# A change to a kernel

A Trainium2 kernel in Tile. Each change is traced through the code before it is run; then its result is given, and at the end why.

## The inputs

From the reference program:

~~~python
D_MODEL = 1024
BATCH = 1
SEQ = 512
DEPTH = 2
N_MIXERS = 2
N_CONV = (DEPTH + 1) // 2
N_ATTN = DEPTH // 2
CONV_WIDTH = 31
N_HEADS = 8
HEAD_DIM = D_MODEL // (2 * N_HEADS)
V_DIM = 2 * HEAD_DIM
Q_BLOCK = 128
NUM_BUCKETS = 32
MAX_EXACT = NUM_BUCKETS // 2
MAX_DISTANCE = 128
D_FF = int(math.ceil(8 * D_MODEL / 3 / 256) * 256)
PLE_DIM = 256
EPS = 1e-6
kernel_name = "hybrid_conformer_diffattn_trunk"
_drawn_inputs = setup_inputs
def setup_inputs(seed: int = 0) -> dict:
    key = jax.random.key(seed)
    ks = iter(jax.random.split(key, 64))
    f32 = jnp.float32
    def nrm(shape, scale):
        return jax.random.normal(next(ks), shape, f32) * scale
    def gain(shape):
        return 1.0 + nrm(shape, 0.05)
    D = D_MODEL
    return {
        "x": nrm((BATCH, SEQ, D), 1.0),
        "p": nrm((DEPTH, BATCH, SEQ, PLE_DIM), 1.0),
        "conv_norm_g": gain((N_CONV, D)),
        "conv_w_pw1": nrm((N_CONV, D, 2 * D), D ** -0.5),
        "conv_b_pw1": nrm((N_CONV, 2 * D), 0.02),
        "conv_dw_w": nrm((N_CONV, CONV_WIDTH, D), CONV_WIDTH ** -0.5),
        "conv_dw_b": nrm((N_CONV, D), 0.02),
        "conv_ln_g": gain((N_CONV, D)),
        "conv_ln_b": nrm((N_CONV, D), 0.02),
        "conv_w_pw2": nrm((N_CONV, D, D), D ** -0.5),
        "conv_b_pw2": nrm((N_CONV, D), 0.02),
        "attn_norm_g": gain((N_ATTN, D)),
        "attn_w_qkv": nrm((N_ATTN, D, 3 * D), D ** -0.5),
        "attn_q_norm_g": gain((N_ATTN, HEAD_DIM)),
        "attn_k_norm_g": gain((N_ATTN, HEAD_DIM)),
        "attn_lambda_q1": nrm((N_ATTN, HEAD_DIM), 0.1),
        "attn_lambda_k1": nrm((N_ATTN, HEAD_DIM), 0.1),
        "attn_lambda_q2": nrm((N_ATTN, HEAD_DIM), 0.1),
        "attn_lambda_k2": nrm((N_ATTN, HEAD_DIM), 0.1),
        "attn_sub_norm_g": gain((N_ATTN, V_DIM)),
        "attn_w_o": nrm((N_ATTN, D, D), D ** -0.5),
        "rel_bias": nrm((NUM_BUCKETS, N_HEADS), 0.5),
        "ffn_norm_g": gain((DEPTH, D)),
        "ffn_w_gate": nrm((DEPTH, D, D_FF), D ** -0.5),
        "ffn_w_up": nrm((DEPTH, D, D_FF), D ** -0.5),
        "ffn_w_down": nrm((DEPTH, D_FF, D), D_FF ** -0.5),
        "ple_norm_g": gain((DEPTH, D)),
        "ple_w_gate": nrm((DEPTH, D, D), D ** -0.5),
        "ple_w_proj": nrm((DEPTH, PLE_DIM, D), PLE_DIM ** -0.5),
    }
def setup_inputs(seed=0):
    import zlib
    import numpy as np
    out = dict(_drawn_inputs(seed))
    spreads = {}
    factors = {'conv_b_pw1': 3.077,
     'conv_ln_b': 3.371,
     'attn_q_norm_g': 3.123,
     'attn_k_norm_g': 3.233,
     'attn_lambda_k1': 2.939,
     'attn_lambda_k2': 4.573,
     'attn_sub_norm_g': 2.749,
     'ple_norm_g': 5.69}
    for name, (base, spread) in spreads.items():
        noise = np.random.default_rng([zlib.crc32(name.encode()), seed]).standard_normal(out[name].shape)
        drawn = base * np.exp(spread * noise) if base else spread * noise
        out[name] = __import__('jax').numpy.asarray(drawn.astype(out[name].dtype))
    for name, factor in factors.items():
        out[name] = (out[name] * factor).astype(out[name].dtype)
    return out
~~~

## The kernel

This version passes the check below.

~~~python
import math
from contextlib import ExitStack
import numpy as np
import concourse.bass as bass
import concourse.tile as tile
from concourse import mybir
from concourse._compat import with_exitstack
from concourse.masks import make_identity
F32 = mybir.dt.float32
F32R = mybir.dt.float32r
AF = mybir.ActivationFunctionType
ALU = mybir.AluOpType
AX = mybir.AxisListType
PSUM = bass.MemoryType.PSUM
DRAM = bass.MemoryType.DRAM
P = 128
S = 512
D = 1024
NC = D // P
NH = 8
DH = 64
KW = 31
DFF = 2816
FC = DFF // P
PARTS = [(0, 8), (8, 8), (16, 6)]
EPS = 1e-6
LAMBDA_INIT = 0.8 - 0.6 * math.exp(-0.3 * 1)
NEG = -1.0e30
RW = 640
VEC = {}
_at = 0
for _n, _c in (
    ("conv_g", 8), ("b_pw1", 16), ("dw_b", 8), ("ln_g", 8), ("ln_b", 8), ("b_pw2", 8),
    ("attn_g", 8), ("ffn_g0", 8), ("ffn_g1", 8), ("ple_g0", 8), ("ple_g1", 8),
    ("sub_g", 1), ("q_g", 1), ("k_g", 1), ("dw_w", 8 * KW),
):
    VEC[_n] = (_at, _c)
    _at += _c
NV = _at
N_PW1, N_PROJ, N_PW2, N_PLE, N_V, N_QK, N_WO = 16, 2, 8, 8, 8, 16, 8
N_FFN = sum(2 * n + NC for _, n in PARTS)
PE_TAPS = (0, 5, 5, 6, 6, 6, 8, 14)
POOL_TAPS = (12, 11, 11, 11, 11, 11, 10, 6)
@with_exitstack
def trunk(ctx, tc, xT, pT, wts, vec, rel, onehot, lamv, out):
    nc = tc.nc
    V, A, G, T = nc.vector, nc.scalar, nc.gpsimd, nc.tensor
    pool = ctx.enter_context(tc.tile_pool(name="sb", bufs=1))
    psum = ctx.enter_context(tc.tile_pool(name="ps", bufs=1, space=PSUM))
    dram = ctx.enter_context(tc.tile_pool(name="dr", bufs=1, space=DRAM))
    uid = [0]
    def sb(shape, tag, bufs, dt=F32):
        uid[0] += 1
        return pool.tile(shape, dt, tag=tag, name=f"{tag}_{uid[0]}", bufs=bufs)
    def ps(tag, bufs, shape=(P, S)):
        uid[0] += 1
        return psum.tile(list(shape), F32, tag=tag, name=f"{tag}_{uid[0]}", bufs=bufs)
    mm = lambda: ps("mm", 4)
    sc = lambda: ps("sc", 2)
    tp = lambda: ps("tp", 2)
    wk = lambda dt=F32, shape=(P, S): sb(list(shape), "wk", 4, dt)
    big = lambda dt=F32, shape=(P, S): sb(list(shape), "big", 5, dt)
    f = lambda ap: ap.bitcast(F32)
    vt = sb([P, NV], "vec", 1)
    NVA = VEC["dw_w"][0]
    nc.scalar.dma_start(vt[:, :NVA], vec[:, :NVA])
    def col(name, i=0):
        a, _ = VEC[name]
        return vt[:, a + i : a + i + 1]
    ident = sb([P, P], "ident", 1)
    make_identity(nc, ident)
    ones = sb([P, P], "ones", 1)
    V.memset(ones, 1.0)
    mhalf = sb([P, 8], "mhalf", 1)
    V.memset(mhalf, -0.5)
    wnext = [0]
    def weight(n=1024, pieces=1, between=()):
        i = wnext[0]
        wnext[0] += 1
        raw = sb([P, 1024], "wraw", 2)
        hi = sb([P, 1024], "whi", 4, F32R)
        lo = sb([P, 1024], "wlo", 4, F32R)
        for k in range(pieces):
            cut = slice(k * n // pieces, (k + 1) * n // pieces)
            nc.sync.dma_start(raw[:, cut], wts[i, :, cut])
            if k < len(between):
                between[k]()
            A.copy(hi[:, cut], raw[:, cut])
            V.tensor_tensor(lo[:, cut], raw[:, cut], f(hi[:, cut]), ALU.subtract)
        return hi, lo
    def mm3(acc, a, b, first, last):
        (ah, al), (bh, bl) = a, b
        T.matmul(acc, al, bh, start=first, stop=False)
        T.matmul(acc, ah, bl, start=False, stop=False)
        T.matmul(acc, ah, bh, start=False, stop=last)
    def wpart(w, k):
        return tuple(t[:, k * P : (k + 1) * P] for t in w)
    def both(t):
        return t[0], t[1]
    h = [sb([P, S], f"h{c}", 1) for c in range(NC)]
    def split_scaled(src, scale, hi, lo):
        A.activation(hi, src, AF.Copy, scale=scale)
        V.scalar_tensor_tensor(lo, src, scale, f(hi), ALU.mult, ALU.subtract)
    class Norm:
        def __init__(self, g, acc_engine=None):
            self.g, self.u, self.acc = g, [], sb([P, S], "acc", 1)
            self.eng = acc_engine or G
        def chunk(self, c):
            hi = sb([P, S], f"A{2 * c}", 1, F32R)
            lo = sb([P, S], f"A{2 * c + 1}", 1, F32R)
            split_scaled(h[c], col(self.g, c), hi, lo)
            self.u.append((hi, lo))
            if c == 0:
                A.activation(self.acc, h[c], AF.Square)
            else:
                sq = wk()
                A.activation(sq, h[c], AF.Square)
                self.eng.tensor_tensor(self.acc, self.acc, sq, ALU.add)
        def columns(self):
            t = tp()
            for b in range(4):
                T.matmul(t[:, b : b + 1], self.acc[:, b * P : (b + 1) * P], ones[:, 0:1], start=True, stop=True)
            return rsqrt_cols(t[:, 0:4], 4, 1.0 / D)
        def rows(self):
            r = sb([P, S], "rb", 1)
            A.copy(r, to_rows(self.columns()))
            return r
    def rsqrt_cols(src, n, inv):
        v = sb([P, 8], "v8", 2)
        V.tensor_scalar(v[:, :n], src, inv, EPS, ALU.mult, ALU.add)
        r = sb([P, 8], "r8", 2)
        G.tensor_tensor(r[:, :n], v[:, :n], mhalf[:, :n], ALU.pow)
        return r[:, :n]
    def to_rows(r):
        dg = wk()
        V.tensor_tensor(
            dg.rearrange("p (b t) -> p b t", b=4),
            ident.unsqueeze(1).to_broadcast([P, 4, P]),
            r.unsqueeze(2).to_broadcast([P, 4, P]),
            ALU.mult,
        )
        t = tp()
        T.matmul(t, ones, dg, start=True, stop=True)
        return t
    norm = Norm("conv_g", V)
    def load(c):
        return lambda: nc.sync.dma_start(h[c], xT[c])
    w0 = weight(pieces=2, between=(load(0),))
    norm.chunk(0)
    w1 = weight(pieces=2, between=(load(1), load(2)))
    pairs = [(w1, w0)]
    for c in range(3, NC):
        load(c)()
    nc.sync.dma_start(vt[:, NVA:], vec[:, NVA:])
    for c in range(1, NC):
        norm.chunk(c)
    NPE = max(PE_TAPS)
    dwh = sb([P, NC, NPE], "dwh", 1, F32R)
    dwl = sb([P, NC, NPE], "dwl", 1, F32R)
    dww = vt[:, VEC["dw_w"][0] : VEC["dw_w"][0] + NC * KW].rearrange("p (c j) -> p c j", c=NC)[:, :, 0:NPE]
    A.copy(dwh, dww)
    V.tensor_tensor(dwl, dww, f(dwh), ALU.subtract)
    def pfeatures(layer):
        raw = sb([P, 1024], "C0", 2)
        nc.scalar.dma_start(raw, pT[layer])
        hi, lo = sb([P, 1024], "C1", 2, F32R), sb([P, 1024], "C2", 2, F32R)
        A.copy(hi, raw)
        V.tensor_tensor(lo, raw, f(hi), ALU.subtract)
        return hi, lo
    def project(ph, m, w, o):
        acc = mm()
        for k in range(2):
            mm3(
                acc,
                wpart(w, 2 * (m % 4) + k),
                tuple(t[:, k * S : (k + 1) * S] for t in ph),
                k == 0,
                k == 1,
            )
        A.copy(o, acc)
        return o
    y = []
    PAD = KW - 1
    ups = {}
    accs = {}
    dgs = [0]
    rb = None
    tmean = None
    def half(w):
        acc = mm()
        for k in range(NC):
            mm3(acc, wpart(w, k), norm.u[k], k == 0, k == NC - 1)
        return acc
    def wt(c, j):
        return col("dw_w", c * KW + j)
    def pe_taps(c):
        up = ups[c]
        acc = accs[c] = sc()
        if not PE_TAPS[c]:
            return
        uh = sb([P, S + PAD], "wth", 2, F32R)
        ul = sb([P, S + PAD], "wtl", 2, F32R)
        A.copy(uh, up)
        V.tensor_tensor(ul, up, f(uh), ALU.subtract)
        for j in range(PE_TAPS[c]):
            if j % 2 == 0:
                dg = sb([P, 4, P], f"D{dgs[0] % 8}", 1, F32R)
                dgs[0] += 1
            dh, dl = dg[:, j % 2 * 2], dg[:, j % 2 * 2 + 1]
            A.activation(dh, ident, AF.Copy, scale=f(dwh[:, c, j : j + 1]))
            A.activation(dl, ident, AF.Copy, scale=f(dwl[:, c, j : j + 1]))
            mm3(
                acc, (dh, dl), (uh[:, j : j + S], ul[:, j : j + S]),
                j == 0, j == PE_TAPS[c] - 1,
            )
    def other_taps(c):
        up, acc = ups[c], accs[c]
        tap = lambda j: up[:, j : j + S]
        a, b = PE_TAPS[c], PE_TAPS[c] + POOL_TAPS[c]
        pacc = wk()
        for j in range(a, b):
            if j == a:
                A.activation(pacc, tap(j), AF.Identity, scale=wt(c, j), bias=col("dw_b", c))
            else:
                pr = big()
                A.activation(pr, tap(j), AF.Copy, scale=wt(c, j))
                G.tensor_tensor(pacc, pacc, pr, ALU.add)
        if not a:
            V.tensor_scalar(acc, tap(b), wt(c, b), None, ALU.mult)
            b += 1
        for j in range(b, KW):
            V.scalar_tensor_tensor(acc, tap(j), wt(c, j), acc, ALU.mult, ALU.add)
        yc = sb([P, S], f"B{c}", 1)
        V.tensor_tensor(yc, acc, pacc, ALU.add)
        y.append(yc)
    def mean(c):
        T.matmul(tmean, ones, y[c], start=(c == 0), stop=(c == NC - 1))
    for c in range(NC):
        wa, wg = pairs[c]
        if c == 0:
            pg, pa = half(wg), half(wa)
            rb = norm.rows()
            tmean = tp()
        if c + 1 < NC:
            pairs.append((weight(), weight())[::-1])
        if c > 0:
            pg = half(wg)
            pe_taps(c - 1)
            pa = half(wa)
        tg, ta = big(), big()
        V.tensor_tensor(tg, pg, rb, ALU.mult)
        A.activation(tg, tg, AF.Sigmoid, bias=col("b_pw1", 8 + c))
        V.tensor_tensor(ta, pa, rb, ALU.mult)
        up = ups[c] = sb([P, S + PAD], f"C{c % 4}", 2)
        G.memset(up[:, :PAD], 0.0)
        V.scalar_tensor_tensor(up[:, PAD:], ta, col("b_pw1", c), tg, ALU.add, ALU.mult)
        if c > 0:
            other_taps(c - 1)
        if c > 1:
            mean(c - 2)
    pe_taps(NC - 1)
    mean(NC - 2)
    other_taps(NC - 1)
    mean(NC - 1)
    tvar = sc()
    for c in range(NC):
        V.scalar_tensor_tensor(y[c], tmean, -1.0 / D, y[c], ALU.mult, ALU.add)
        sq = wk()
        A.activation(sq, y[c], AF.Square)
        T.matmul(tvar, ones, sq, start=(c == 0), stop=(c == NC - 1))
    vs = sb([P, 8], "v8", 2)
    junk = wk()
    for b in range(4):
        V.tensor_tensor_reduce(
            out=junk[:, b * P : (b + 1) * P], in0=tvar[:, b * P : (b + 1) * P], in1=ident,
            scale=1.0, scalar=0.0, op0=ALU.mult, op1=ALU.add, accum_out=vs[:, b : b + 1],
        )
    lrow = to_rows(rsqrt_cols(vs[:, 0:4], 4, 1.0 / D))
    pp = []
    scr1 = dram.tile([NC, P, S], F32, tag="pp1", name="pp1")
    for layer in range(2):
        ph = pfeatures(layer)
        for m in range(NC):
            if m % 4 == 0:
                w = weight()
            if layer == 0:
                pp.append(project(ph, m, w, sb([P, S], f"D{m}", 1)))
            else:
                nc.scalar.dma_start(scr1[m], project(ph, m, w, big()))
    z = []
    for c in range(NC):
        V.tensor_tensor(y[c], y[c], lrow, ALU.mult)
        A.activation(y[c], y[c], AF.Silu, scale=col("ln_g", c), bias=col("ln_b", c))
        hi = sb([P, S], f"A{2 * c}", 1, F32R)
        lo = sb([P, S], f"A{2 * c + 1}", 1, F32R)
        A.copy(hi, y[c])
        V.tensor_tensor(lo, y[c], f(hi), ALU.subtract)
        z.append((hi, lo))
    def linear(n_in, src, consume, group0=1):
        m = 0
        while m < NC:
            g = group0 if m == 0 else 1
            ws = [weight(n_in * P) for _ in range(g)]
            accs = [mm() for _ in range(g)]
            for k in range(n_in):
                for w_, a_ in zip(ws, accs):
                    mm3(a_, wpart(w_, k), src[k], k == 0, k == n_in - 1)
            for i in range(g):
                consume(m + i, accs[i])
            m += g
    norm = Norm("ffn_g0")
    def add_conv(m, acc):
        V.scalar_tensor_tensor(h[m], acc, col("b_pw2", m), h[m], ALU.add, ALU.add)
        norm.chunk(m)
    linear(NC, z, add_conv, 3)
    def ffn(norm, after):
        rb = None
        for at, (f0, n) in enumerate(PARTS):
            hid = []
            for i in range(n):
                wg, wu = weight(), weight()
                pg, pu = mm(), mm()
                for k in range(NC):
                    mm3(pg, wpart(wg, k), norm.u[k], k == 0, k == NC - 1)
                for k in range(NC):
                    mm3(pu, wpart(wu, k), norm.u[k], k == 0, k == NC - 1)
                if rb is None:
                    rb = norm.rows()
                tg, tu = big(), big()
                V.tensor_tensor(tg, pg, rb, ALU.mult)
                A.activation(tg, tg, AF.Silu)
                V.tensor_tensor(tu, pu, rb, ALU.mult)
                V.tensor_tensor(tu, tu, tg, ALU.mult)
                hl = sb([P, 2, S], f"B{i}", 1, F32R)
                A.copy(hl[:, 0], tu)
                V.tensor_tensor(hl[:, 1], tu, f(hl[:, 0]), ALU.subtract)
                hid.append((hl[:, 0], hl[:, 1]))
            def add(m, acc):
                V.tensor_tensor(h[m], acc, h[m], ALU.add)
                if at == len(PARTS) - 1:
                    after.chunk(m)
            linear(n, hid, add, 2)
    def ple(norm, pp, after):
        rb = []
        def gate(m, acc):
            if not rb:
                rb.append(norm.rows())
            t = big()
            V.tensor_tensor(t, acc, rb[0], ALU.mult)
            A.activation(t, t, AF.Sigmoid)
            V.tensor_tensor(t, t, pp[m], ALU.mult)
            V.tensor_tensor(h[m], h[m], t, ALU.add)
            after(m)
        linear(NC, norm.u, gate)
    n2 = Norm("ple_g0")
    ffn(norm, n2)
    norm = Norm("attn_g")
    ple(n2, pp, norm.chunk)
    rl = sb([33, NH], "rl", 1)
    V.memset(rl, 1.0)
    nc.scalar.dma_start(rl[0:32, :], rel)
    oh = sb([33, RW], "C0", 2)
    nc.scalar.dma_start(oh, onehot)
    brow = sb([NH, RW], "C1", 2)
    for k in range(2):
        t = tp()
        T.matmul(t[0:NH, 0 : RW // 2], rl, oh[:, k * (RW // 2) : (k + 1) * (RW // 2)], start=True, stop=True)
        V.tensor_copy(brow[:, k * (RW // 2) : (k + 1) * (RW // 2)], t[0:NH, 0 : RW // 2])
    scr = dram.tile([NH, RW], F32, tag="scr", name="scr")
    nc.scalar.dma_start(scr, brow)
    def bias(hd):
        b = sb([P, S], "bias", 2)
        nc.scalar.dma_start(b, bass.AP(scr.tensor, scr.offset + hd * RW, [[1, P], [1, S]]))
        return b
    lv = wk(F32, (P, 4, DH))
    nc.scalar.dma_start(lv, bass.AP(lamv.tensor, lamv.offset, [[0, P], [DH, 4], [1, DH]]))
    V.tensor_tensor(lv[:, 0:2], lv[:, 0:2], lv[:, 2:4], ALU.mult)
    lam = sb([P, 4], "lam", 1)
    V.tensor_reduce(out=lam[:, 0:2], in_=lv[:, 0:2], op=ALU.add, axis=AX.X)
    A.activation(lam[:, 0:2], lam[:, 0:2], AF.Exp)
    V.tensor_tensor(lam[:, 2:3], lam[:, 1:2], lam[:, 0:1], ALU.subtract)
    V.tensor_scalar(lam[:, 3:4], lam[:, 2:3], -LAMBDA_INIT, None, ALU.add)
    mlam = lam[:, 3:4]
    gains = sb([P, 2], "gains", 1)
    V.tensor_scalar(gains[:, 0:1], col("q_g"), float(DH) ** -0.5, None, ALU.mult)
    V.tensor_scalar(gains[:, 1:2], col("sub_g"), 1.0 - LAMBDA_INIT, None, ALU.mult)
    u = norm.u
    rcol = [None]
    def slab():
        ws = [weight() for _ in range(4)]
        return [
            tuple(t[:, j * S : (j + 1) * S] for t in ws[k])
            for k in range(4)
            for j in range(2)
        ]
    def tokens(ws, tb):
        acc = mm()
        for k in range(NC):
            a = tuple(t[:, tb * P : (tb + 1) * P] for t in u[k])
            mm3(acc, a, ws[k], k == 0, k == NC - 1)
        if rcol[0] is None:
            r = sb([P, 4], "rcol", 1)
            V.tensor_copy(r, norm.columns())
            rcol[0] = r
        return acc, rcol[0][:, tb : tb + 1]
    val = {}
    for s in range(2):
        ws = slab()
        for tb in range(4):
            acc, r = tokens(ws, tb)
            vt_ = sb([P, 4, 2, P], f"B{4 * s + tb}", 1, F32R)
            a3 = acc.rearrange("p (h d) -> p h d", h=4)
            A.activation(vt_[:, :, 0, :], a3, AF.Copy, scale=r)
            V.scalar_tensor_tensor(vt_[:, :, 1, :], a3, r, f(vt_[:, :, 0, :]), ALU.mult, ALU.subtract)
            for i in range(4):
                val[4 * s + i, tb] = vt_[:, i].rearrange("p a d -> p (a d)")
    qk = {}
    def unit(pair, ws, tb):
        if tb == 0:
            qk[pair] = [sb([P, 2, S], f"C{i}", 2, F32R) for i in range(4)]
        acc, r = tokens(ws, tb)
        q = big()
        A.activation(q, acc, AF.Copy, scale=r)
        sq = wk()
        G.tensor_tensor(sq, q, q, ALU.mult)
        ss = sb([P, 8], "v8", 2)
        V.tensor_reduce(out=ss, in_=sq.rearrange("p (g d) -> p g d", g=8), op=ALU.add, axis=AX.X)
        rs = rsqrt_cols(ss, 8, 1.0 / DH)
        q3 = q.rearrange("p (g d) -> p g d", g=8)
        G.tensor_tensor(q3, q3, rs.unsqueeze(2).to_broadcast([P, 8, DH]), ALU.mult)
        return pair, tb, q
    def unit_end(pair, tb, q):
        qh, ql, kh, kl = qk[pair]
        t = tp()
        for i in range(4):
            T.transpose(t[:, i * P : (i + 1) * P], q[:, i * P : (i + 1) * P], ident)
        t4 = t.rearrange("p (h c t) -> p h c t", h=2, c=2)
        for c, g, hi, lo in ((0, gains[:, 0:1], qh, ql), (1, col("k_g"), kh, kl)):
            cut = slice(tb * P, (tb + 1) * P)
            A.activation(hi[:, :, cut], t4[:, :, c], AF.Copy, scale=g)
            V.scalar_tensor_tensor(lo[:, :, cut], t4[:, :, c], g, f(hi[:, :, cut]), ALU.mult, ALU.subtract)
    biases = {}
    state = {}
    def stage_s(hd, qb):
        if qb == 0:
            biases[hd] = bias(hd)
        b = biases[hd]
        n = (qb + 1) * P
        brev = bass.AP(b.tensor, b.offset + (S - 1) - (S - n), [list(b.ap[0]), [-1, n]])
        qh, ql, kh, kl = qk[hd // 2]
        i = hd % 2
        es, st = [], sb([P, 8], "st", 4)
        for c in range(2):
            rows = slice(c * DH, (c + 1) * DH)
            cut = slice(qb * P, (qb + 1) * P)
            acc = sc()
            mm3(
                acc[:, :n],
                (qh[rows, i, cut], ql[rows, i, cut]),
                (kh[rows, i, 0:n], kl[rows, i, 0:n]),
                True, True,
            )
            e = big()
            V.tensor_tensor_reduce(
                out=e[:, :n], in0=acc[:, :n], in1=brev, scale=-1.0, scalar=3.0e38,
                op0=ALU.add, op1=ALU.min, accum_out=st[:, c : c + 1],
            )
            A.activation(e[:, :n], e[:, :n], AF.Exp, scale=-1.0, bias=st[:, c : c + 1], accum_out=st[:, 2 + c : 3 + c])
            es.append(e)
        V.reciprocal(st[:, 4:6], st[:, 2:4])
        V.tensor_tensor(st[:, 6:7], st[:, 5:6], mlam, ALU.mult)
        V.tensor_scalar(es[1][:, :n], es[1][:, :n], st[:, 6:7], None, ALU.mult)
        V.scalar_tensor_tensor(es[0][:, :n], es[0][:, :n], st[:, 4:5], es[1][:, :n], ALU.mult, ALU.add)
        state[hd, qb] = es[0]
    def stage_t(hd, qb):
        w_ = state[hd, qb]
        n = (qb + 1) * P
        t = tp()
        for k in range(qb + 1):
            T.transpose(t[:, k * P : (k + 1) * P], w_[:, k * P : (k + 1) * P], ident)
        hi, lo = sb([P, S], "wth", 2, F32R), sb([P, S], "wtl", 2, F32R)
        A.copy(hi[:, :n], t[:, :n])
        V.tensor_tensor(lo[:, :n], t[:, :n], f(hi[:, :n]), ALU.subtract)
        state[hd, qb] = hi, lo
    oacc = {}
    osb = {}
    def stage_a(hd, qb):
        if qb % 2 == 0:
            oacc[hd, qb // 2] = mm()
        o = oacc[hd, qb // 2][:, (qb % 2) * 2 * P : (qb % 2 + 1) * 2 * P]
        hi, lo = state[hd, qb]
        for k in range(qb + 1):
            cut = slice(k * P, (k + 1) * P)
            T.matmul(o, hi[:, cut], val[hd, k], start=(k == 0), stop=False)
            T.matmul(o[:, 0:P], lo[:, cut], val[hd, k][:, 0:P], start=False, stop=(k == qb))
        if qb % 2 == 1:
            if qb == 1:
                osb[hd] = sb([P, S], f"D{hd}", 1)
            half = osb[hd][:, (qb // 2) * 2 * P : (qb // 2 + 1) * 2 * P].rearrange("p (a d) -> p a d", a=2)
            t4 = oacc[hd, qb // 2].rearrange("p (a c d) -> p a c d", a=2, c=2)
            A.copy(half, t4[:, :, 1])
            V.tensor_tensor(half, t4[:, :, 0], half, ALU.add)
        if qb == 3:
            o_ = osb[hd]
            sq = wk()
            A.activation(sq, o_, AF.Square)
            ss = sb([P, 8], "v8", 2)
            V.tensor_reduce(out=ss[:, 0:4], in_=sq.rearrange("p (g d) -> p g d", g=4), op=ALU.add, axis=AX.X)
            rs = rsqrt_cols(ss[:, 0:4], 4, 1.0 / P)
            o3 = o_.rearrange("p (g d) -> p g d", g=4)
            G.tensor_tensor(o3, o3, rs.unsqueeze(2).to_broadcast([P, 4, P]), ALU.mult)
    ot = {}
    def stage_o(hd):
        t = tp()
        for i in range(4):
            T.transpose(t[:, i * P : (i + 1) * P], osb[hd][:, i * P : (i + 1) * P], ident)
        hi = sb([P, S], f"A{2 * hd}", 1, F32R)
        lo = sb([P, S], f"A{2 * hd + 1}", 1, F32R)
        split_scaled(t, gains[:, 1:2], hi, lo)
        ot[hd] = (hi, lo)
    def attention(heads):
        todo = [(hd, qb) for hd in heads for qb in range(4)]
        for n in range(len(todo) + 3):
            if n < len(todo):
                stage_s(*todo[n])
            if 0 <= n - 2 < len(todo):
                stage_t(*todo[n - 2])
            if 0 <= n - 3 < len(todo):
                stage_a(*todo[n - 3])
            yield
    def drive(gen, n):
        for _ in range(n):
            next(gen, None)
    steps = attention(range(NH))
    waiting = None
    for pair in range(4):
        ws = slab()
        for tb in range(4):
            now = unit(pair, ws, tb)
            if waiting:
                unit_end(*waiting)
            waiting = now
            if pair > 0:
                drive(steps, 2)
    unit_end(*waiting)
    for hd in range(5):
        stage_o(hd)
    for hd in range(5, NH):
        drive(steps, 4 if hd < NH - 1 else 99)
        stage_o(hd)
    for m in range(NC):
        pp[m] = sb([P, S], f"D{m}", 1)
        nc.scalar.dma_start(pp[m], scr1[m])
    norm = Norm("ffn_g1")
    def add_attn(m, acc):
        V.tensor_tensor(h[m], acc, h[m], ALU.add)
        norm.chunk(m)
    linear(NC, [ot[hd] for hd in range(NH)], add_attn, 4)
    n2 = Norm("ple_g1")
    ffn(norm, n2)
    def store(m):
        nc.sync.dma_start(out[m], h[m])
    ple(n2, pp, store)
def _stationary(w):
    k, n = w.shape
    return w.reshape(k // P, P, n // P, P).transpose(2, 1, 0, 3).reshape(n // P, P, k)
def _moving(w):
    return w.reshape(4, 2, P, S).transpose(0, 2, 1, 3).reshape(4, P, 2 * S)
def _onehot():
    i = np.arange(RW)
    n = i - (P - 1)
    m = np.maximum(n, 1).astype(np.float32)
    large = 16 + (np.log(m / np.float32(16)) / np.float32(math.log(8)) * np.float32(16)).astype(np.int32)
    b = np.where(n < 16, np.maximum(n, 0), np.minimum(large, 31))
    oh = np.zeros((33, RW), np.float32)
    keep = n >= 0
    oh[b[keep], i[keep]] = 1.0
    oh[32, ~keep] = NEG
    return oh
def _layout(a):
    def pad(t):
        return np.concatenate([t, np.zeros(t.shape[:2] + (1024 - t.shape[2],), t.dtype)], 2) if t.shape[2] < 1024 else t
    tiles = []
    pw1 = _stationary(a["conv_w_pw1"][0])
    for c in range(NC):
        tiles += [pw1[8 + c], pw1[c]]
    def proj(i):
        t = _stationary(a["ple_w_proj"][i])
        return [t[4 * j : 4 * j + 4].transpose(1, 0, 2).reshape(P, 1024) for j in range(2)]
    def ffn(i):
        g, u = _stationary(a["ffn_w_gate"][i]), _stationary(a["ffn_w_up"][i])
        r = []
        for f0, n in PARTS:
            for c in range(f0, f0 + n):
                r += [g[c], u[c]]
            r += list(pad(_stationary(a["ffn_w_down"][i][f0 * P : (f0 + n) * P])))
        return r
    tiles += proj(0) + proj(1)
    tiles += list(_stationary(a["conv_w_pw2"][0]))
    tiles += ffn(0)
    tiles += list(_stationary(a["ple_w_gate"][0]))
    qkv = a["attn_w_qkv"][0]
    for s in range(2):
        tiles += list(_moving(qkv[:, 2 * D + s * S : 2 * D + (s + 1) * S]))
    for pr in range(4):
        cols = []
        for hd in (2 * pr, 2 * pr + 1):
            cols += [qkv[:, hd * P : (hd + 1) * P], qkv[:, D + hd * P : D + (hd + 1) * P]]
        tiles += list(_moving(np.concatenate(cols, 1)))
    tiles += list(_stationary(a["attn_w_o"][0]))
    tiles += ffn(1)
    tiles += list(_stationary(a["ple_w_gate"][1]))
    def chunks(v):
        return v.reshape(-1, P).T
    vecs = {
        "conv_g": a["conv_norm_g"][0], "b_pw1": a["conv_b_pw1"][0], "dw_b": a["conv_dw_b"][0],
        "ln_g": a["conv_ln_g"][0], "ln_b": a["conv_ln_b"][0], "b_pw2": a["conv_b_pw2"][0],
        "attn_g": a["attn_norm_g"][0], "ffn_g0": a["ffn_norm_g"][0], "ffn_g1": a["ffn_norm_g"][1],
        "ple_g0": a["ple_norm_g"][0], "ple_g1": a["ple_norm_g"][1], "sub_g": a["attn_sub_norm_g"][0],
        "q_g": np.tile(a["attn_q_norm_g"][0], 2), "k_g": np.tile(a["attn_k_norm_g"][0], 2),
    }
    cols = [chunks(vecs[n]) for n in VEC if n != "dw_w"]
    cols.append(a["conv_dw_w"][0].T.reshape(NC, P, KW).transpose(1, 0, 2).reshape(P, NC * KW))
    return {
        "xT": a["x"][0].T.reshape(NC, P, S),
        "pT": a["p"][:, 0].transpose(0, 2, 1).reshape(2, 2, P, S).transpose(0, 2, 1, 3).reshape(2, P, 2 * S),
        "wts": np.stack(tiles),
        "vec": np.concatenate(cols, 1),
        "rel": a["rel_bias"],
        "onehot": _onehot(),
        "lamv": np.stack([a[f"attn_lambda_{n}"][0] for n in ("q1", "q2", "k1", "k2")]),
    }
def kernel(**inputs):
    import concourse.bacc as bacc
    from concourse.bass_utils import run_bass_kernel_spmd
    arrays = {k: np.ascontiguousarray(v) for k, v in _layout({k: np.asarray(v) for k, v in inputs.items()}).items()}
    nc = bacc.Bacc("TRN2", target_bir_lowering=False, num_devices=1)
    ins = {
        k: nc.dram_tensor(f"in_{k}", v.shape, mybir.dt.from_np(v.dtype), kind="ExternalInput").ap()
        for k, v in arrays.items()
    }
    out = nc.dram_tensor("out_t", (NC, P, S), F32, kind="ExternalOutput").ap()
    with tile.TileContext(nc) as tc:
        trunk(tc, *ins.values(), out)
    r = run_bass_kernel_spmd(nc, [{f"in_{k}": v for k, v in arrays.items()}], core_ids=[0])
    got = np.asarray(r.results[0]["out_t"])
    return np.ascontiguousarray(got.reshape(D, S).T)[None]
~~~

## The check

Each version is built for the chip and then run in the instruction-level simulator with its race detector on. The run must end, and the outputs must be finite and agree with the reference within bounds. A version can fail by a data race, a semaphore race, a deadlock, NaN or inf, wrong values, a read of memory that it has not written, or a refusal by the build. The simulator fills memory that was never written with NaN and refuses most reads of bytes that still belong to an earlier tile. Tile gives a tile its slot at its first write; tiles of one tag take their slots in the order in which the code first writes them, while other ready work may be reordered; a deadlock over slots is found when the kernel is built.

## Change 1, to the kernel above

~~~diff
--- before.py
+++ after.py
@@ -1,4 +1,5 @@
 import math
+from functools import partial
 from contextlib import ExitStack
 import numpy as np
 import concourse.bass as bass
@@ -39,8 +40,8 @@
 NV = _at
 N_PW1, N_PROJ, N_PW2, N_PLE, N_V, N_QK, N_WO = 16, 2, 8, 8, 8, 16, 8
 N_FFN = sum(2 * n + NC for _, n in PARTS)
-PE_TAPS = (0, 5, 5, 6, 6, 6, 8, 14)
-POOL_TAPS = (12, 11, 11, 11, 11, 11, 10, 6)
+PE_TAPS = (0, 5, 5, 6, 6, 7, 10, 18)
+POOL_TAPS = (12, 11, 11, 11, 11, 11, 10, 5)
 @with_exitstack
 def trunk(ctx, tc, xT, pT, wts, vec, rel, onehot, lamv, out):
     nc = tc.nc
@@ -142,7 +143,7 @@
         t = tp()
         T.matmul(t, ones, dg, start=True, stop=True)
         return t
-    norm = Norm("conv_g", V)
+    norm = Norm("conv_g")
     def load(c):
         return lambda: nc.sync.dma_start(h[c], xT[c])
     w0 = weight(pieces=2, between=(load(0),))
@@ -167,7 +168,7 @@
         A.copy(hi, raw)
         V.tensor_tensor(lo, raw, f(hi), ALU.subtract)
         return hi, lo
-    def project(ph, m, w, o):
+    def project(ph, m, w, o, step=lambda: None):
         acc = mm()
         for k in range(2):
             mm3(
@@ -177,6 +178,7 @@
                 k == 0,
                 k == 1,
             )
+            step()
         A.copy(o, acc)
         return o
     y = []
@@ -184,6 +186,7 @@
     ups = {}
     accs = {}
     dgs = [0]
+    parts = {}
     rb = None
     tmean = None
     def half(w):
@@ -194,14 +197,10 @@
     def wt(c, j):
         return col("dw_w", c * KW + j)
     def pe_taps(c):
-        up = ups[c]
         acc = accs[c] = sc()
         if not PE_TAPS[c]:
             return
-        uh = sb([P, S + PAD], "wth", 2, F32R)
-        ul = sb([P, S + PAD], "wtl", 2, F32R)
-        A.copy(uh, up)
-        V.tensor_tensor(ul, up, f(uh), ALU.subtract)
+        uh, ul = parts[c]
         for j in range(PE_TAPS[c]):
             if j % 2 == 0:
                 dg = sb([P, 4, P], f"D{dgs[0] % 8}", 1, F32R)
@@ -222,7 +221,7 @@
             if j == a:
                 A.activation(pacc, tap(j), AF.Identity, scale=wt(c, j), bias=col("dw_b", c))
             else:
-                pr = big()
+                pr = sb([P, S], f"C{2 + j % 2}", 2)
                 A.activation(pr, tap(j), AF.Copy, scale=wt(c, j))
                 G.tensor_tensor(pacc, pacc, pr, ALU.add)
         if not a:
@@ -251,9 +250,13 @@
         V.tensor_tensor(tg, pg, rb, ALU.mult)
         A.activation(tg, tg, AF.Sigmoid, bias=col("b_pw1", 8 + c))
         V.tensor_tensor(ta, pa, rb, ALU.mult)
-        up = ups[c] = sb([P, S + PAD], f"C{c % 4}", 2)
+        up = ups[c] = sb([P, S + PAD], f"C{c % 2}", 2)
         G.memset(up[:, :PAD], 0.0)
         V.scalar_tensor_tensor(up[:, PAD:], ta, col("b_pw1", c), tg, ALU.add, ALU.mult)
+        if PE_TAPS[c]:
+            parts[c] = sb([P, S + PAD], "wth", 2, F32R), sb([P, S + PAD], "wtl", 2, F32R)
+            A.copy(parts[c][0], up)
+            V.tensor_tensor(parts[c][1], up, f(parts[c][0]), ALU.subtract)
         if c > 0:
             other_taps(c - 1)
         if c > 1:
@@ -277,16 +280,11 @@
         )
     lrow = to_rows(rsqrt_cols(vs[:, 0:4], 4, 1.0 / D))
     pp = []
-    scr1 = dram.tile([NC, P, S], F32, tag="pp1", name="pp1")
-    for layer in range(2):
-        ph = pfeatures(layer)
-        for m in range(NC):
-            if m % 4 == 0:
-                w = weight()
-            if layer == 0:
-                pp.append(project(ph, m, w, sb([P, S], f"D{m}", 1)))
-            else:
-                nc.scalar.dma_start(scr1[m], project(ph, m, w, big()))
+    ph = pfeatures(0)
+    for m in range(NC):
+        if m % 4 == 0:
+            w = weight()
+        pp.append(project(ph, m, w, sb([P, S], f"D{m}", 1)))
     z = []
     for c in range(NC):
         V.tensor_tensor(y[c], y[c], lrow, ALU.mult)
@@ -393,11 +391,13 @@
             for k in range(4)
             for j in range(2)
         ]
-    def tokens(ws, tb):
+    def tokens(ws, tb, between=()):
         acc = mm()
         for k in range(NC):
             a = tuple(t[:, tb * P : (tb + 1) * P] for t in u[k])
             mm3(acc, a, ws[k], k == 0, k == NC - 1)
+            if k < len(between):
+                between[k]()
         if rcol[0] is None:
             r = sb([P, 4], "rcol", 1)
             V.tensor_copy(r, norm.columns())
@@ -415,10 +415,10 @@
             for i in range(4):
                 val[4 * s + i, tb] = vt_[:, i].rearrange("p a d -> p (a d)")
     qk = {}
-    def unit(pair, ws, tb):
+    def unit(pair, ws, tb, between):
         if tb == 0:
             qk[pair] = [sb([P, 2, S], f"C{i}", 2, F32R) for i in range(4)]
-        acc, r = tokens(ws, tb)
+        acc, r = tokens(ws, tb, between)
         q = big()
         A.activation(q, acc, AF.Copy, scale=r)
         sq = wk()
@@ -518,39 +518,44 @@
         lo = sb([P, S], f"A{2 * hd + 1}", 1, F32R)
         split_scaled(t, gains[:, 1:2], hi, lo)
         ot[hd] = (hi, lo)
-    def attention(heads):
-        todo = [(hd, qb) for hd in heads for qb in range(4)]
-        for n in range(len(todo) + 3):
-            if n < len(todo):
-                stage_s(*todo[n])
-            if 0 <= n - 2 < len(todo):
-                stage_t(*todo[n - 2])
-            if 0 <= n - 3 < len(todo):
-                stage_a(*todo[n - 3])
-            yield
-    def drive(gen, n):
-        for _ in range(n):
-            next(gen, None)
-    steps = attention(range(NH))
+    todo = [(hd, qb) for hd in range(NH) for qb in range(4)]
+    stages = []
+    for n in range(len(todo) + 3):
+        for stage, at in ((stage_s, n), (stage_t, n - 2), (stage_a, n - 3)):
+            if 0 <= at < len(todo):
+                stages.append((n, partial(stage, *todo[at])))
+    def take(n):
+        got, stages[:n] = [s for _, s in stages[:n]], []
+        return got
     waiting = None
     for pair in range(4):
         ws = slab()
         for tb in range(4):
-            now = unit(pair, ws, tb)
+            between = take(6) if 4 * pair + tb > 4 else []
             if waiting:
-                unit_end(*waiting)
-            waiting = now
-            if pair > 0:
-                drive(steps, 2)
+                between.append(partial(unit_end, *waiting))
+            waiting = unit(pair, ws, tb, between)
     unit_end(*waiting)
-    for hd in range(5):
+    done = [0]
+    def step():
+        if not stages:
+            return
+        n, s = stages.pop(0)
+        s()
+        while done[0] < NH and (n - 6) // 4 > done[0]:
+            stage_o(done[0])
+            done[0] += 1
+    ph = pfeatures(1)
+    pp = []
+    for m in range(NC):
+        if m % 4 == 0:
+            w = weight()
+        step()
+        pp.append(project(ph, m, w, sb([P, S], f"D{m}", 1), step))
+    while stages:
+        step()
+    for hd in range(done[0], NH):
         stage_o(hd)
-    for hd in range(5, NH):
-        drive(steps, 4 if hd < NH - 1 else 99)
-        stage_o(hd)
-    for m in range(NC):
-        pp[m] = sb([P, S], f"D{m}", 1)
-        nc.scalar.dma_start(pp[m], scr1[m])
     norm = Norm("ffn_g1")
     def add_attn(m, acc):
         V.tensor_tensor(h[m], acc, h[m], ALU.add)
@@ -595,7 +600,7 @@
                 r += [g[c], u[c]]
             r += list(pad(_stationary(a["ffn_w_down"][i][f0 * P : (f0 + n) * P])))
         return r
-    tiles += proj(0) + proj(1)
+    tiles += proj(0)
     tiles += list(_stationary(a["conv_w_pw2"][0]))
     tiles += ffn(0)
     tiles += list(_stationary(a["ple_w_gate"][0]))
@@ -607,6 +612,7 @@
         for hd in (2 * pr, 2 * pr + 1):
             cols += [qkv[:, hd * P : (hd + 1) * P], qkv[:, D + hd * P : D + (hd + 1) * P]]
         tiles += list(_moving(np.concatenate(cols, 1)))
+    tiles += proj(1)
     tiles += list(_stationary(a["attn_w_o"][0]))
     tiles += ffn(1)
     tiles += list(_stationary(a["ple_w_gate"][1]))
~~~

### Trace

1. Hunks, in order.
 - `partial` import.
 - `PE_TAPS`/`POOL_TAPS`: chunks 5, 6 and 7 change, and `NPE` goes from 14 to 18.
 - `Norm("conv_g")`: the accumulation moves from the Vector engine to GpSimd.
 - `project` gains `step`, called after each k.
 - `parts`: the `wth`/`wtl` split moves from `pe_taps` to the place where `up` is made.
 - `pr` moves from `big` to `C2`/`C3`, and `up` to `C{c % 2}`.
 - The layer-1 projection and `scr1` leave the early phase.
 - `tokens`/`unit` gain `between`.
 - The attention generator becomes the list `stages`, with `take` and `step`. Layer-1 `pfeatures` and `project` now run beside the attention tail, into tags `D{m}`.
 - `_layout`: `proj(1)` moves behind the qkv tiles.

2. Taps. For c=7, a=18 and b=23, so the Vector engine does 23..30. For c=6, 10+10=20; for c=5, 7+11=18. `dww` takes `[:, :, 0:18]` of 31 columns, in range. `dwh` and `dwl` each grow by 8*4*4 = 128 bytes, small. c=7 makes nine `dg` tiles over eight D tags with one slot each; the ninth waits for the first's three-matmul groups, which precede it and need nothing later. This closes.

3. Could `Norm("conv_g")` on GpSimd meet an illegal operand? `self.acc` and `sq` are SBUF tiles, so the rule against GpSimd in PSUM is not touched. Closed.

4. Does `parts[c]` exist before `pe_taps(c)` reads it? It is set in trip c under `if PE_TAPS[c]`, after both writes of `up` (`G.memset` and the Vector write). `pe_taps(c)` runs in trip c+1, or after the loop for 7. c=0 returns before `uh, ul = parts[c]`. Slots: `parts[c]` needs `parts[c-2]` free, and `pe_taps(c-2)` was written in trip c-1. Closed.

5. Tag C in the convolution: `up[c]` uses C0 or C1, two slots each, so `up[c]` waits for `up[c-4]`, whose `other_taps` is long past. `pr` alternates over C2 and C3, each read at once by the GpSimd add. The tags already hold 4 KiB tiles later, so no growth. This holds.

6. Weight order. The consumer now reads pw1, two projection tiles, pw2, ffn, ple gate, two value slabs, four qk slabs, two projection tiles, wo. `_layout` gives `proj(0)`, pw2, ffn, gate, qkv, `proj(1)`, wo. Indices agree.

7. How many stages exist? n=0 and n=1 give one each, n=2 gives two, n=3..31 give three each (87), n=32 and 33 give two each, n=34 gives one: 96. `take(6)` runs when `4 * pair + tb > 4`, that is for units 5..15, eleven times: 66. `between` then has at most seven entries against eight k trips, so none is dropped.

8. Are the qk tiles ready for the stages placed there? Unit 8 takes stages 24..29 by count after 4+14: `a4, s8, t6, a5, s9, t7`. `s9` reads token blocks 0 and 1 of pair 1; those were written by `unit_end` in units 5 and 6. Before unit 8 `s7` has been issued, so pair 0's tiles have had their last read before pair 2 writes the same C slots in unit 9. Unit 12 takes `a12, s16, t14, a13, s17, t15`; pair 2's blocks 0 and 1 exist, and `s15` was issued in unit 11. Nothing wrong here.

9. State at the project loop. 66 = 4 + 20*3 + 2: n=3..22 whole, then `s23` and `t21`. Thirty remain: `a20`; then `s, t, a` for n=24..31 (24 stages); `t30, a29`; `t31, a30`; `a31`. `pfeatures(1)` takes C0, C1 and C2 slots held by pair 2, whose last reader `s23` is already written. Fine.

10. Each m makes three `step()` calls: one before `project` and two inside. The tile `sb([P, S], f"D{m}", 1)` is first written by `A.copy(o, acc)` at the end of `project`, after those three.
 - m=0: `a20` (n=23): (23-6)//4 = 4, so `stage_o(0..3)` run. Then `s24, t22`. `pp[0]` follows `stage_o(0)`, good.
 - m=2: `a22, s26, t24`; at n=26, 20//4 = 5, so `stage_o(4)`. `pp[4]` comes later, good.

11. m=5: `a25, s29, t27`. (29-6)//4 = 5, so `stage_o(5)` is not yet issued, while `osb[5]` (D5) was first written in `a21`. `pp[5]`'s copy therefore waits for a reader written afterwards. Is that a cycle? `stage_o(5)` is issued at n=30 in m=6, and its transposes, the readers of `osb[5]`, need `osb[5]`, `ident` and a `tp` slot; none depends on `pp[5]`. Ready work may be reordered past the waiting copy, so this alone need not lock. `pp[6]` has the same shape: `osb[6]` comes at `a25`, before it.

12. m=7: stages popped by then are 24 of 30. The last three are `a27, s31, t29`. Left after the loop: `a28, t30, a29, t31, a30, a31`. Where is `osb[7]` born? In `stage_a`, `if qb == 1: osb[hd] = sb([P, S], f"D{hd}", 1)`. Head 7 has indices 28..31, so qb=1 is `a29`, which runs in `while stages: step()`, after `pp[7]` has been first written into D7. Both use tag `D7`, one slot.

13. Follow the order on D7: `pp[7]`, then `osb[7]`. `pp[7]` is last read by `V.tensor_tensor(t, t, pp[m], ALU.mult)` in the final `ple(n2, pp, store)`. That needs `n2`, thus the second `ffn`, thus `linear(NC, [ot[hd] ...], add_attn, 4)`, thus `ot[7]`, thus `stage_o(7)`, which transposes `osb[7]`. `osb[7]` cannot get the slot until `pp[7]` is released. The cycle closes through data dependencies, and since first writes of one tag keep code order, reordering other work does not open it.

14. Weighing. Taps, tag C, weight order and qk timing hold. The D7 cycle is certain on every schedule and arises while slots are assigned, before any value is computed. Steps 11's waits on D5 and D6 are only late, not cyclic. The forecast is that the build reports a deadlock over the D7 slot.

Verdict before the run: it deadlocks (chance of passing: 3 in 100).

### Result

The version deadlocked.

~~~text
DeadlockException: Deadlock detected!
Tile whi_1452_7270 (needed by I-7273, InstTensorCopy from kernel.py::89) is waiting for a slot of tag 'whi' of pool 'sb' (bufs=4); all of that tag's slots are held by whi_1425_7116, whi_1428_7122, whi_1431_7128, whi_1434_7134.
Tile D7_1408_7058 (needed by I-7059, InstTensorCopy from kernel.py::501) is waiting for a slot of tag 'D7' of pool 'sb' (bufs=1); all of that tag's slots are held by D7_1394_7008.
Tile wraw_1465_7347 (needed by I-7350, InstDMACopy from kernel.py::86) is waiting for a slot of tag 'wraw' of pool 'sb' (bufs=2); all of that tag's slots are held by wraw_1451_7269, wraw_1458_7308.
Tile mm_1438_7141 (needed by I-7149, InstMatmult from kernel.py::94) is waiting for a slot of tag 'mm' of pool 'ps' (bufs=4); all of that tag's slots are held by mm_1404_7043, mm_1412_7070, mm_1436_7139, mm_1437_7140.
If the tiles on a line above must be live at the same time, raise bufs= for their tag or give some of them another tag.
  line 649, in kernel: with tile.TileContext(nc) as tc:
~~~

## Trying a fix

Steps 12 and 13 found this fault: `D7_1408_7058`, needed by I-7059, is `osb[7]`, and `D7_1394_7008` is `pp[7]` in the sole D7 slot. The repair gives `pp[5]` to `pp[7]` C0 and C3 slots, whose readers precede them, also ending step 11's waits.

~~~diff
--- before.py
+++ after.py
@@ -552,5 +552,6 @@
             w = weight()
         step()
-        pp.append(project(ph, m, w, sb([P, S], f"D{m}", 1), step))
+        home = (f"D{m}", 1) if m < 5 else ("C0" if m == 5 else "C3", 2)
+        pp.append(project(ph, m, w, sb([P, S], *home), step))
     while stages:
         step()
~~~

`pp[5]` reuses C0 from the pair 2 and `raw` slots once `raw` is split; `pp[6]` takes pair 2's C3 slot after `s23`, and `pp[7]` takes pair 3's after `s31`, stage 23 of the 24 popped. Nothing claims C later, and each tile is 2 KiB in a 4 KiB slot, so no space is added. D0 to D4 follow their `stage_o` calls. The risk left is a numerical or race fault that the build stop concealed. Chance of passing: 88 in 100.

The patched version passed the check.

The run confirms that with `pp[5]` to `pp[7]` outside the D tags the kernel builds and passes; the patched version was not run on a chip. The counter `uid` bears out the two names on the D7 line: the `sb` call for `osb[7]` in `a29` is the 14th tile call after that for `pp[7]`, and 1408 - 1394 = 14. The patch cures the fault and keeps the projection beside the attention tail, and costs three half-used 4 KiB slots. The moves of `pp[5]` and `pp[6]` were not tested alone, so the run does not prove that they are needed.

## Why change 1 failed

Tile gives a slot at the first write, in code order within a tag, and `D7` has one slot (`bufs=1`). The order in which `step()` pops the stages beside the projections therefore decides the case.

Before the change, the layer-1 `pp[m]` also used `D{m}`, but it was parked in `scr1` and loaded only after every `stage_o`, so each head's `osb` was born and read before `pp[m]` claimed the slot.

On a chip. The build stops while the instructions are being ordered, so no program exists and nothing reaches a chip.

The trace in hindsight. Steps 12 and 13 decided it, and the build stopped as step 14 forecast.

Step 8 is false in "stages 24..29 by count after 4+14": unit 8 takes indices 18..23. The stages it lists, `a4, s8, t6, a5, s9, t7`, are the right ones.

Recounted and holding: 96 stages, 66 taken, 30 left, 24 popped in the loop, six after it.

Step 11's view of D5 and D6 is supported: among the D tags the message lists only D7. The patched version passed, so the check found no further fault in the lines that the patch kept.

To carry over. When a long-lived result is moved into single-slot tags shared with tiles that a staged schedule creates, count which stages run before each first write. In such a tag, a tile first written after the long-lived one closes a cycle when that one's last read depends on it.
